# A change to a kernel

A Trainium2 kernel in raw Bass. Each change is traced through the code before it is run; then its result is given, and at the end why.

## The inputs

From the reference program:

~~~python
D_MODEL = 1024
BATCH = 1
SEQ = 512
DEPTH = 1
DEC_BATCH = 8
DEC_SEQ = 1
PAST_LEN = 4096
PAGE_SIZE = 128
CHUNK = 128
A_HEADS = 8
A_HEAD_DIM = D_MODEL // A_HEADS
A_WIDTH = A_HEADS * A_HEAD_DIM
B_HEAD_DIM = 64
B_HEADS = D_MODEL // B_HEAD_DIM
B_WIDTH = B_HEADS * B_HEAD_DIM
W_LORA = 64
A_LORA = 64
G_LORA = 128
SHIFT_WIDTH = 3 * B_WIDTH + W_LORA + A_LORA + G_LORA
OFF_U = 0
OFF_V = A_WIDTH
OFF_SHIFT = 2 * A_WIDTH
OFF_GATE_A = OFF_SHIFT + SHIFT_WIDTH
OFF_GATE_B = OFF_GATE_A + D_MODEL
IN_COLS = OFF_GATE_B + D_MODEL
N_GROUPS = 4
EXPERTS_PER_GROUP = 8
N_EXPERTS = N_GROUPS * EXPERTS_PER_GROUP
TOP_K = 2
D_EXPERT = 256
RMS_EPS = 1e-6
LN_EPS = 1e-5
GN_EPS = 64e-5
kernel_name = 'hybrid_sgu_rwkv7_hmoe_step'
~~~

The reference program's inputs, by name, type and shape:

~~~text
x_prompt: float32 [1, 512, 1024]
x_sample: float32 [8, 1, 1024]
state_wkv: float32 [1, 8, 16, 64, 64]
state_shift: float32 [1, 8, 3328]
norm_mix_w: float32 [1, 1024]
w_in: float32 [1, 1024, 7424]
sgu_ln_w: float32 [1, 8, 128]
sgu_ln_b: float32 [1, 8, 128]
sgu_w_s: float32 [1, 8, 128, 128]
sgu_b: float32 [1, 8, 128]
rwkv_mu: float32 [1, 3328]
w_lora_up: float32 [1, 64, 1024]
w_bias: float32 [1, 1024]
a_lora_up: float32 [1, 64, 1024]
a_bias: float32 [1, 1024]
g_lora_up: float32 [1, 128, 1024]
k_k: float32 [1, 1024]
k_a: float32 [1, 1024]
r_k: float32 [1, 16, 64]
lnx_w: float32 [1, 16, 64]
lnx_b: float32 [1, 16, 64]
proj_a: float32 [1, 1024, 1024]
proj_b: float32 [1, 1024, 1024]
w_out: float32 [1, 1024, 1024]
norm_ffn_w: float32 [1, 1024]
router_group: float32 [1, 1024, 4]
router_group_bias: float32 [1, 4]
router_expert: float32 [1, 1024, 32]
router_expert_bias: float32 [1, 32]
moe_w_gate: float32 [1, 32, 1024, 256]
moe_w_up: float32 [1, 32, 1024, 256]
moe_w_down: float32 [1, 32, 256, 1024]
norm_final_w: float32 [1024]
~~~

## The kernel

This version passes the check below. Parts that the changes do not touch are left out, as marked.

~~~python
import math
from contextlib import ExitStack
import concourse.bass as bass
from concourse import mybir
F32 = mybir.dt.float32
I32 = mybir.dt.int32
ALU = mybir.AluOpType
ACT = mybir.ActivationFunctionType
AX = mybir.AxisListType
P = 128
D = 1024
NK = D // P
TP = 512
TS = 8
T = TP + TS
# ... lines 16 to 24 left out
OFF_V = D
OFF_SHIFT = 2 * D
SHIFT = 3 * D + 256
NSH = SHIFT // P
OFF_GA = OFF_SHIFT + SHIFT
OFF_GB = OFF_GA + D
NE = 32
# ... lines 32 to 39 stand in the diff
VEC = {name: (n * NP, NSH if name == "rwkv_mu" else NP) for n, name in enumerate(VEC_NAMES)}
NVEC = (len(VEC_NAMES) - 1) * NP + NSH
class Steps:
    def __init__(self, eng, sem, base=0):
        self.eng, self.sem, self.n, self.base = eng, sem, 0, base
    def did(self, ins):
        ins.then_inc(self.sem, 1)
        self.n += 1
    def wait(self):
        self.eng.wait_ge(self.sem, self.base + self.n)
# ... lines 50 to 58 left out
    for _ in range(3):
        step.did(eng.tensor_tensor(t, y, y, ALU.mult))
        step.wait()
        step.did(eng.scalar_tensor_tensor(out=t, in0=t, scalar=-0.5, in1=x, op0=ALU.mult, op1=ALU.mult))
        step.wait()
        step.did(eng.scalar_tensor_tensor(out=y, in0=t, scalar=1.5, in1=y, op0=ALU.add, op1=ALU.mult))
# ... lines 65 to 70 left out
    start, rows = VEC[name]
    return m.vecs[:, start:start + rows]
def open_phase(nc):
    ctx, sems = ExitStack(), []
    def sem(name):
        sems.append(nc.alloc_semaphore(name))
        return sems[-1]
# ... lines 78 to 81 left out
    return ctx, (lambda n, s, d=F32: ctx.enter_context(nc.sbuf_tensor(n, s, d))), \
        (lambda n, s, d=F32: ctx.enter_context(nc.psum_tensor(n, s, d))), sem
def constants(eng, m, step, s_ident):
    def select(view, op, base, pattern, cm, fill):
        step.wait()
        step.did(eng.affine_select(out=view, in_=view, compare_op=op, fill=fill, base=base,
                                   pattern=pattern, channel_multiplier=cm))
# ... lines 89 to 97 left out
    eng.sem_inc(s_ident, 1)
# ... lines 99 to 102 left out
    for half in range(2):
        rows = m.causal[HD * half:HD * (half + 1), :]
# ... lines 105 to 117 left out
def phase_tokens(nc, m, a):
    ctx, sb, ps, sem = open_phase(nc)
    with ctx:
        x = sb("x_tok", [P, NT + 1, D])
        sq = sb("x_sq", [P, D])
        rows = sb("vec_rows", [P, P])
# ... lines 124 to 126 left out
        half = sb("x_half", [P, NT + 1])
# ... lines 128 to 130 left out
        s_x = [sem(f"t_x{j}") for j in range(NT + 1)]
# ... lines 132 to 135 left out
        block = ctx.enter_context(nc.Block())
        @block.gpsimd
        def _(eng):
            constants(eng, m, Steps(eng, s_const), s_ident)
        @block.sync
        def _(eng):
            for j in range(NT):
                eng.dma_start(x[:, j, :], a["x_prompt"][0, j * P:(j + 1) * P, :]).then_inc(s_x[j], 16)
            eng.dma_start(x[0:TS, NT, :], a["x_sample"][:, 0, :]).then_inc(s_x[NT], 16)
        @block.scalar
        def _(eng):
            for name, (start, n) in VEC.items():
                ap = m.flat[name]
                eng.dma_start(rows[start:start + n, :], ap.rearrange("(r c) -> r c", c=P)).then_inc(s_vec, 16)
            eng.dma_start(shift_rows[:, :], a["state_shift"][0]).then_inc(s_shift, 16)
            eng.wait_ge(s_zero, 1)
            for j in range(NT + 1):
                n = P if j < NT else TS
                eng.wait_ge(s_x[j], 16)
                if j:
                    eng.wait_ge(s_sq, j)
                eng.activation(sq[0:n, :], x[0:n, j, :], ACT.Square, accum_out=ms[0:n, j:j + 1]).then_inc(s_sq, 1)
        @block.vector
        def _(eng):
# ... lines 160 to 165 left out
            eng.tensor_scalar(ms[:, :], ms[:, :], 1.0 / D, RMS_EPS, ALU.mult, ALU.add).then_inc(s_ms, 1)
# ... lines 167 to 180 left out
        def _(eng):
            eng.wait_ge(s_ident, 1)
            eng.wait_ge(s_vec, 16 * len(VEC))
            eng.transpose(psv[:, 0:NVEC], rows[0:NVEC, :], m.ident[0:NVEC, 0:NVEC]).then_inc(s_vt, 1)
# ... lines 185 to 188 left out
            for j in range(NT + 1):
                n = P if j < NT else TS
                eng.wait_ge(s_scaled, j + 1)
                for h in range(2):
                    if j >= 2:
                        eng.wait_ge(s_xe, 2 * (j - 2) + h + 1)
                    for k in range(4):
                        kk = 4 * h + k
# ... lines 197 to 203 left out
    step.did(eng.scalar_tensor_tensor(out=out, in0=diff[:, :], scalar=mu, in1=cols[:, 1:T + 1],
                                      op0=ALU.mult, op1=ALU.add))
# ... lines 206 to 214 left out
def phase_lora_inputs(nc, m, a):
    ctx, sb, ps, sem = open_phase(nc)
    with ctx:
# ... lines 218 to 227 left out
        s_p, s_e, s_step, s_xs, s_t = (sem("l_" + n) for n in ("p", "e", "step", "xs", "t"))
        block = ctx.enter_context(nc.Block())
        @block.sync
        def _(eng):
            for n in range(2):
                at = OFF_SHIFT + 3 * D + n * P
                eng.dma_start(w[:, n], w_cols(a["w_in"], slice(at, at + P))).then_inc(s_w[n], 16)
            eng.dma_start(ws[:, :, :], a["sgu_w_s"][0].rearrange("h t s -> t h s")).then_inc(s_ws, 16)
        @block.gpsimd
        def _(eng):
            eng.wait_ge(s_ws, 16)
            eng.affine_select(out=ws[:, :, :], in_=ws[:, :, :], compare_op=ALU.is_ge, fill=0.0, base=0,
                              pattern=[[0, NP], [-1, P]], channel_multiplier=1).then_inc(s_wm, 1)
        @block.tensor
        def _(eng):
            for n in range(2):
                eng.wait_ge(s_w[n], 16)
                project(eng, psp[:, n], w[:, n], m.xT).then_inc(s_p, 1)
            eng.wait_ge(s_wm, 1)
            for h in range(NP):
                last = eng.transpose(psw[:, h // 4, (h % 4) * P:(h % 4 + 1) * P], ws[:, h, :], m.ident[:, :])
            last.then_inc(s_wt, 1)
            eng.wait_ge(s_we, 1)
            eng.matmul(ps0[:, 0:NP], m.ones[0:1, :], m.wst[0:1, :, 0], start=True, stop=True).then_inc(s_wt, 1)
        @block.scalar
        def _(eng):
            for n in range(2):
                eng.wait_ge(s_p, n + 1)
                eng.activation(split(cols[:, n, 1:T + 1]), halves(psp[:, n]), ACT.Copy).then_inc(s_e, 1)
            eng.wait_ge(s_xs, 1)
            eng.activation(m.lora_in[0:HD, :], xs[0:HD, 0, :], ACT.Tanh)
            eng.activation(m.lora_in[HD:P, :], xs[HD:P, 0, :], ACT.Copy)
            eng.wait_ge(s_xs, 2)
            eng.activation(m.gate_in[:, :], xs[:, 1, :], ACT.Tanh, scale=0.5).then_inc(s_t, 1)
# ... lines 262 to 283 left out
    ctx, sb, ps, sem = open_phase(nc)
# ... lines 285 to 307 left out
        block = ctx.enter_context(nc.Block())
# ... lines 309 to 442 left out
def phase_chunks(nc, m, a):
    ctx, sb, ps, sem = open_phase(nc)
    with ctx:
# ... lines 446 to 454 left out
        X = sb("ck_X", [P, NP, P])
# ... lines 456 to 464 left out
        s_eo, s_tb, s_nt, s_w, s_xz, s_rhs, s_u, s_y, s_s = \
# ... lines 466 to 469 left out
        block = ctx.enter_context(nc.Block())
# ... lines 471 to 726 left out
        def _(eng):
            eng.wait_ge(s_sto, G)
            eng.dma_start(a["new_wkv_prompt"][0, 0].rearrange("(n e) i j -> i n e j", e=2),
                          sto[:, :, :].rearrange("i n (e j) -> i n e j", e=2)).then_inc(s_out, 16)
            eng.wait_ge(s_out, 16)
def phase_sample_vectors(nc, m, a):
    ctx, sb, ps, sem = open_phase(nc)
    with ctx:
        tok = sb("sv_tok", [TS, 6, D])
        sh = sb("sv_sh", [3 * NSH, 3, P])
        pst = ps("sv_ps", [P, 6, 512])
        psh = ps("sv_psh", [P, 512])
        s_w, s_t, s_e, s_h, s_he, s_out, s_q = (sem("v_" + n) for n in ("w", "t", "e", "h", "he", "out", "q"))
        block = ctx.enter_context(nc.Block())
        @block.scalar
        def _(eng):
            eng.activation(m.lw_sample[:, :, :], m.lw_sample[:, :, :], ACT.Exp).then_inc(s_w, 1)
            for n in range(6):
                eng.wait_ge(s_t, n + 1)
                eng.activation(tok[:, n, :].rearrange("b (h c) -> b h c", h=2), pst[0:TS, 2 * (n % 3):2 * (n % 3) + 2, :],
                               ACT.Copy).then_inc(s_e, 1)
# ... lines 748 to 762 left out
        def _(eng):
            eng.wait_ge(s_h, 1)
            eng.tensor_copy(sh[:, :, :], psh[0:3 * NSH, 0:3 * P].rearrange("r (n c) -> r n c", n=3)).then_inc(s_he, 1)
        @block.sync
        def _(eng):
            eng.wait_ge(s_he, 1)
            eng.dma_start(a["new_shift_prompt"][0, 0].rearrange("(c p) -> c p", p=P), sh[0:NSH, 0, :]).then_inc(s_out, 16)
            eng.dma_start(a["new_shift_sample"][0, 0:2].rearrange("t (c p) -> (t c) p", p=P), sh[NSH:3 * NSH, 0, :]).then_inc(s_out, 16)
            for n in range(1, 3):
                eng.dma_start(a["new_shift_sample"][0, 3 * n - 1:3 * n + 2].rearrange("t (c p) -> (t c) p", p=P), sh[:, n, :])\
                   .then_inc(s_out, 16)
            eng.wait_ge(s_e, 6)
            eng.dma_start(m.d_sample.rearrange("n b c -> b n c"), tok[:, :, :]).then_inc(s_q, 16)
            eng.wait_ge(s_q, 16)
            eng.dma_start(m.sv[:, :, :], m.d_sample.rearrange("n b (h j) -> (b h) n j", j=HD)).then_inc(m.s_sv, 16)
            eng.wait_ge(s_out, 64)
def phase_gating(nc, m, a):
    ctx, sb, ps, sem = open_phase(nc)
    with ctx:
# ... lines 782 to 786 left out
        gu = sb("uv_gu", [P, T])
# ... lines 788 to 793 left out
        half = sb("uv_half", [P, NT + 1])
        pause = sb("uv_pause", [P, 1])
        gate = sb("uv_gate", [P, T])
# ... lines 797 to 802 left out
        pst = ps("uv_pst", [P, 512])
# ... lines 804 to 813 left out
        block = ctx.enter_context(nc.Block())
# ... lines 815 to 954 left out
        def _(eng):
# ... lines 956 to 959 left out
            r, wd, k, v, aa, b = (m.sv[:, n, :] for n in range(6))
# ... lines 961 to 981 left out
            eng.sem_inc(s_sdone, 1)
# ... lines 983 to 985 left out
            eng.sem_inc(s_y, 1)
def load_merge(eng, m, a, slot, c):
    for n, src in enumerate((w_cols(a["w_in"], bass.ds(c * P + OFF_GA, P)), w_cols(a["w_in"], bass.ds(c * P + OFF_GB, P)),
                             w_cols(a["proj_a"], bass.ds(c * P, P)), w_cols(a["proj_b"], bass.ds(c * P, P)))):
        eng.dma_start(m.w_merge[:, slot, n], src).then_inc(m.s_merge[slot], 16)
def phase_head_norm(nc, m, a):
    ctx, sb, ps, sem = open_phase(nc)
    with ctx:
# ... lines 994 to 997 left out
        psg = ps("hn_psg", [P, 2, 512])
        s_w = [sem("h_w0"), sem("h_w1")]
        (s_m, s_g, s_v, s_yc, s_sq, s_var, s_gate) = \
            (sem("h_" + n) for n in ("m", "g", "v", "yc", "sq", "var", "gate"))
        block = ctx.enter_context(nc.Block())
        @block.sync
        def _(eng):
            def load(slot, p):
                eng.dma_start(gl[:, slot, :], a["g_lora_up"][0, :, bass.ds(p * P, P)]).then_inc(s_w[slot], 16)
            for slot in range(2):
                load(slot, slot)
            for slot in range(2):
                load_merge(eng, m, a, slot, slot)
            with eng.Fori(1, NP // 2) as i:
                for slot in range(2):
                    eng.wait_ge(s_g, i * 2 + (slot - 1))
                    load(slot, i * 2 + slot)
        @block.tensor
        def _(eng):
            with eng.Fori(0, NP // 2) as i:
# ... lines 1018 to 1024 left out
                for x in range(2):
                    p = i * 2 + x
                    eng.wait_ge(s_w[x], i * 16 + 16)
                    eng.wait_ge(s_gate, p + 1)
# ... lines 1029 to 1039 left out
        def _(eng):
            eng.sem_inc(s_gate, 1)
            with eng.Fori(0, NP // 2) as i:
                for x in range(2):
                    p = i * 2 + x
                    eng.wait_ge(s_yc, p + 2)
                    eng.activation(sq[:, x, :], m.yb[:, bass.ds(p, 1), :].rearrange("p a t -> p (a t)"), ACT.Square)\
                       .then_inc(s_sq, 1)
                    eng.wait_ge(s_g, p + 1)
                    eng.activation(split(m.og[:, bass.ds(p, 1), :].rearrange("p a t -> p (a t)")), halves(psg), ACT.Copy)\
                       .then_inc(s_gate, 1)
        @block.vector
        def _(eng):
            for s in (s_yc, s_var):
                eng.sem_inc(s, 1)
# ... lines 1055 to 1067 left out
def phase_merge(nc, m, a):
    ctx, sb, ps, sem = open_phase(nc)
    with ctx:
# ... lines 1071 to 1076 left out
        s_g, s_t, s_mg, s_yb, s_step, s_ln, s_rs = (sem("m_" + n) for n in ("g", "t", "mg", "yb", "step", "ln", "rs"))
        block = ctx.enter_context(nc.Block())
        @block.sync
        def _(eng):
            eng.dma_start(m.w_out_lo, a["w_out"][0, 0:NK // 2 * P].rearrange("(k p) c -> p k c", p=P)).then_inc(m.s_w_out, 16)
            with eng.Fori(1, NP // 2) as i:
                for slot in range(2):
                    eng.wait_ge(s_p[3], i * 2 + (slot - 1))
                    load_merge(eng, m, a, slot, i * 2 + slot)
        @block.tensor
        def _(eng):
            with eng.Fori(0, NP // 2) as i:
                for x in range(2):
                    c = i * 2 + x
                    eng.wait_ge(s_w[x], i * 64 + 64)
                    for n, src in enumerate((m.xT, m.xT, m.ya, m.yb)):
                        if n < 2:
                            eng.wait_ge(s_g, c * 2 + n + 1)
                        else:
                            eng.wait_ge(s_t, c * 2 + n - 1)
                        if n == 3:
                            eng.wait_ge(s_yb, NP)
                        project(eng, psn[n], w[:, x, n], src).then_inc(s_p[n], 1)
        @block.scalar
        def _(eng):
            eng.sem_inc(s_g, 2)
# ... lines 1103 to 1109 left out
            with eng.Fori(0, NP // 2) as i:
                for x in range(2):
                    c = i * 2 + x
                    for n in range(2):
                        eng.wait_ge(s_p[n], c + 1)
                        eng.wait_ge(s_t, c * 2 + n + 1)
                        eng.activation(split(g[:, n, :]), halves(psn[n]), ACT.Sigmoid).then_inc(s_g, 1)
        @block.vector
        def _(eng):
            eng.sem_inc(s_t, 2)
            for h in range(2):
                eng.wait_ge(s_rs, h + 1)
                with eng.Fori(h * NP // 2, (h + 1) * NP // 2) as p:
# ... lines 1123 to 1133 left out
                    eng.scalar_tensor_tensor(out=at(m.yb), in0=at(m.yb), scalar=col("lnx_b"), in1=at(m.og),
                                             op0=ALU.add, op1=ALU.mult).then_inc(s_yb, 1)
            with eng.Fori(0, NP // 2) as i:
                for x in range(2):
                    c = i * 2 + x
                    for n in range(2):
                        eng.wait_ge(s_g, c * 2 + n + 3)
                        eng.wait_ge(s_p[2 + n], c + 1)
                        eng.tensor_tensor(split(t[:, n, :]), halves(psn[2 + n]), split(g[:, n, :]), ALU.mult).then_inc(s_t, 1)
                    eng.wait_ge(s_t, c * 2 + 4)
# ... lines 1144 to 1146 left out
def load_gate_up(eng, m, a, x, expert):
    for n, src in enumerate((a["moe_w_gate"], a["moe_w_up"])):
        eng.dma_start(m.wgu[x][:, :, n * DE:(n + 1) * DE],
                      src[0, bass.ds(expert, 1)].rearrange("a (k p) f -> p (a k) f", p=P)).then_inc(m.s_gate_up[x], 16)
# ... lines 1151 to 1153 left out
def phase_residual(nc, m, a):
    ctx, sb, ps, sem = open_phase(nc)
    with ctx:
        x2 = sb("rs_x2", [P, NT + 1, D])
        w_hi = sb("rs_w", [P, NK // 2, D])
        rt = sb("rs_rt", [P, NK, NG + NE])
        rb = sb("rs_rb", [P, NG + NE])
        gf = sb("rs_gf", [P, D])
        xn = sb("rs_xn", [P, 2, D])
        xnT = sb("rs_xnT", [P, NK, T])
# ... lines 1164 to 1170 stand in the diff
        s_x = [sem(f"o_in{j}") for j in range(NT + 1)]
        s_tok = [sem(f"o_tok{n}") for n in range(2)]
        (s_w, s_rt, s_o, s_x2, s_sq, s_ms, s_xn, s_t, s_te, s_r, s_lg, s_zero, s_fill, s_tab, s_step) = \
            (sem("o_" + n) for n in ("w", "rt", "o", "x2", "sq", "ms", "xn", "t", "te", "r", "lg",
                                     "zero", "fill", "tab", "step"))
        rows = [P] * NT + [TS]
        block = ctx.enter_context(nc.Block())
        @block.sync
        def _(eng):
            eng.dma_start(w_hi[:, :, :], a["w_out"][0, NK // 2 * P:D].rearrange("(k p) c -> p k c", p=P)).then_inc(s_w, 16)
            for j in range(NT):
                eng.dma_start(x2[:, j, :], a["x_prompt"][0, j * P:(j + 1) * P, :]).then_inc(s_x[j], 16)
            eng.dma_start(x2[0:TS, NT, :], a["x_sample"][:, 0, :]).then_inc(s_x[NT], 16)
            eng.dma_start(gf[:, :], a["norm_ffn_w"].partition_broadcast(P).rearrange("p l d -> p (l d)")).then_inc(s_rt, 16)
            eng.dma_start(rt[:, :, 0:NG], a["router_group"][0].rearrange("(k p) c -> p k c", p=P)).then_inc(s_rt, 16)
            eng.dma_start(rt[:, :, NG:NG + NE], a["router_expert"][0].rearrange("(k p) c -> p k c", p=P)).then_inc(s_rt, 16)
# ... lines 1187 to 1195 left out
            eng.dma_start(m.d_table.rearrange("(p n) c -> p (n c)", p=P), fill[:, :]).then_inc(s_tab, 16)
            for j, n in enumerate(rows):
                eng.wait_ge(s_xn, j + 1)
                eng.dma_start(m.d_tok[j * P:j * P + n, :], xn[0:n, j % 2, :]).then_inc(s_tok[j % 2], 16)
# ... lines 1200 to 1206 left out
        def _(eng):
            eng.memset(fill[:, :], NOBODY).then_inc(s_fill, 1)
        @block.tensor
        def _(eng):
# ... lines 1211 to 1222 left out
            def turn(j, n):
                eng.wait_ge(s_xn, j + 1)
                for h in range(2):
                    if j:
                        eng.wait_ge(s_te, 2 * (j - 1) + h + 1)
                    for k in range(4):
                        last = eng.transpose(pst[:, h, k * n:(k + 1) * n], xn[0:n, j % 2, (4 * h + k) * P:(4 * h + k + 1) * P],
                                             m.ident[0:n, 0:n])
                    last.then_inc(s_t, 1)
# ... lines 1232 to 1238 left out
            for j, n in enumerate(rows):
                eng.wait_ge(s_te, 2 * j + 2)
# ... lines 1241 to 1245 left out
        def _(eng):
            eng.wait_ge(s_zero, 1)
            for j, n in enumerate(rows):
                eng.wait_ge(s_x2, j + 1)
                if j >= 2:
                    eng.wait_ge(s_t, 2 * (j - 1))
                    eng.wait_ge(s_tok[j % 2], 16 * (j // 2))
                eng.activation(xn[0:n, j % 2, :], x2[0:n, j, :], ACT.Square, accum_out=ms[0:n, j:j + 1]).then_inc(s_sq, 1)
        @block.vector
        def _(eng):
# ... lines 1256 to 1258 left out
            def add(j, n):
                eng.wait_ge(s_x[j], 16)
# ... lines 1261 to 1263 left out
            def evacuate(j, n):
                for h in range(2):
                    eng.wait_ge(s_t, 2 * j + h + 1)
                    eng.tensor_copy(xnT[:, 4 * h:4 * h + 4, j * P:j * P + n],
                                    pst[:, h, 0:4 * n].rearrange("p (k t) -> p k t", t=n)).then_inc(s_te, 1)
            eng.wait_ge(s_rt, 80)
            for j, n in enumerate(rows):
# ... lines 1271 to 1273 left out
                eng.tensor_scalar(ms[:, col], ms[:, col], 1.0 / D, RMS_EPS, ALU.mult, ALU.add).then_inc(s_ms, 1)
# ... lines 1275 to 1286 left out
def phase_route(nc, m, a):
    ctx, sb, ps, sem = open_phase(nc)
    NTT = NT + 1
    with ctx:
        mx = sb("ro_mx", [P, NTT])
# ... lines 1292 to 1298 left out
        le = sb("ro_le", [P, NTT, EG])
        e_oh = sb("ro_eoh", [P, 2, NTT, EG])
        top = sb("ro_top", [P, 2, NTT])
        oh = sb("ro_oh", [P, 2, NTT, NE])
        member = sb("ro_member", [P, NTT, NE])
        base = sb("ro_base", [P, NE])
        slot = sb("ro_slot", [P, NTT, NE])
# ... lines 1306 to 1335 stand in the diff
                out = psr[0:n, j * NE:(j + 1) * NE]
                for i in range(j):
                    eng.matmul(out, m.ones[:, 0:n], member[:, i, :], start=(i == 0), stop=False)
                eng.matmul(out, m.below[0:n, 0:n], member[0:n, j, :], start=(j == 0), stop=True)
# ... lines 1340 to 1352 stand in the diff
                step.did(ins)
                step.wait()
            def first_max(src, width, best, out, scratch):
                full = [P, NTT, width]
                do(eng.tensor_reduce(best, src, AX.X, ALU.max))
                do(eng.tensor_tensor(scratch, src, best.unsqueeze(2).to_broadcast(full), ALU.is_ge))
                do(eng.tensor_tensor(scratch, scratch, pr[:, EG - width:EG].unsqueeze(1).to_broadcast(full), ALU.mult))
                do(eng.tensor_reduce(mx[:, :], scratch, AX.X, ALU.max))
                do(eng.tensor_tensor(out, scratch, mx[:, :].unsqueeze(2).to_broadcast(full), ALU.is_equal))
            eng.wait_ge(s_io, 1)
            gl = m.logits[:, :, 0:NG]
            first_max(gl, NG, pg[:, :], g_oh[:, :, :], q4[:, :, :])
            eng.tensor_tensor(gx[:, :, :], gl, pg[:, :].unsqueeze(2).to_broadcast([P, NTT, NG]), ALU.subtract).then_inc(s_d, 1)
# ... lines 1366 to 1377 left out
            eng.sem_inc(s_e, 1)
# ... lines 1379 to 1385 left out
            eng.sem_inc(s_m, 1)
            eng.wait_ge(s_x, 2)
            do(eng.tensor_reduce(pg[:, :], gx[:, :, :], AX.X, ALU.add))
            do(eng.scalar_tensor_tensor(out=pg[:, :], in0=top[:, 1, :], scalar=1.0, in1=pg[:, :], op0=ALU.add, op1=ALU.mult))
            do(eng.reciprocal(m.weight[:, 0, :], pg[:, :]))
            do(eng.tensor_tensor(m.weight[:, 1, :], m.weight[:, 0, :], top[:, 1, :], ALU.mult))
            eng.wait_ge(s_pc, 1)
            rank = psr[:, 0:NTT * NE].rearrange("p (t e) -> p t e", e=NE)
# ... lines 1394 to 1404 stand in the diff
                do(eng.tensor_tensor(over[:, :, :], slot[:, :, :], oh[:, c], ALU.mult))
# ... lines 1406 to 1442 stand in the diff
            eng.dma_start(m.gain[:, :], a["norm_final_w"].partition_broadcast(P)).then_inc(m.s_x2, 16)
# ... lines 1444 to 1595 stand in the diff
    with ctx:
        x2 = m.x2
        y = sb("fi_y", [P, NT + 1, 2, D])
        gf = m.gain
        ms = sb("fi_ms", [P, NT + 1])
        rstd = sb("fi_rstd", [P, NT + 1])
        half = sb("fi_half", [P, NT + 1])
        sq = sb("fi_sq", [P, 2, D])
        s_y = [sem(f"f_y{j}") for j in range(NT + 1)]
        s_x, s_sq, s_ms, s_rs, s_o, s_out, s_zero, s_step = \
            (sem("f_" + n) for n in ("x", "sq", "ms", "rs", "o", "out", "zero", "step"))
        rows = [P] * NT + [TS]
        block = ctx.enter_context(nc.Block())
# ... lines 1609 to 1615 stand in the diff
                eng.dma_start(dst, x2[0:n, j, :]).then_inc(s_out, 16)
            eng.wait_ge(s_out, 16 * (NT + 1))
        @block.vector
        def _(eng):
            step = Steps(eng, s_step)
            eng.memset(ms[:, :], 1.0).then_inc(s_zero, 1)
            eng.wait_ge(m.s_x2, 16 * (NT + 2))
            for j, n in enumerate(rows):
                eng.wait_ge(s_y[j], 16)
# ... lines 1625 to 1627 left out
                eng.scalar_tensor_tensor(out=x2[0:n, j, :], in0=y[0:n, j, 1, :], scalar=m.weight[0:n, 1, j:j + 1],
                                         in1=x2[0:n, j, :], op0=ALU.mult, op1=ALU.add).then_inc(s_x, 1)
            eng.wait_ge(s_sq, NT + 1)
            eng.tensor_scalar(ms[:, :], ms[:, :], 1.0 / D, RMS_EPS, ALU.mult, ALU.add).then_inc(s_ms, 1)
# ... lines 1632 to 1637 left out
        def _(eng):
            eng.wait_ge(s_zero, 1)
            for j, n in enumerate(rows):
                eng.wait_ge(s_x, j + 1)
                if j >= 2:
                    eng.wait_ge(s_sq, j - 1)
                eng.activation(sq[0:n, j % 2, :], x2[0:n, j, :], ACT.Square, accum_out=ms[0:n, j:j + 1]).then_inc(s_sq, 1)
# ... lines 1645 to 1652 left out
    pass
def build(nc, a):
    m = Memory()
    m.flat = {name: a[name].rearrange("l h d -> (l h d)" if name in ("r_k", "lnx_w", "lnx_b") else "l d -> (l d)")
              for name in VEC_NAMES}
    m.d_sample = nc.dram_tensor("d_sample", (6, TS, D), F32, kind="Internal").ap()
# ... lines 1659 to 1666 stand in the diff
    whole, sb = scope()
    with whole:
        m.s_sv = whole.enter_context(nc.semaphore("s_sv"))
        m.s_merge = [whole.enter_context(nc.semaphore(f"s_merge{x}")) for x in range(2)]
        m.s_x2 = whole.enter_context(nc.semaphore("s_x2"))
        m.s_w_out = whole.enter_context(nc.semaphore("s_w_out"))
        m.s_gate_up = [whole.enter_context(nc.semaphore(f"s_gate_up{x}")) for x in range(XG)]
        m.s_down = [whole.enter_context(nc.semaphore(f"s_down{x}")) for x in range(XG)]
        m.ident, m.headones, m.causal, m.below, m.ones, m.level1t = \
            (sb(n, [P, P]) for n in ("ident", "headones", "causal", "below", "ones", "level1t"))
        m.levels = sb("levels", [P, 1 + len(LEVELS), P])
        m.vecs = sb("vecs", [P, NVEC])
        m.shift_prev = sb("shift_prev", [P, NSH, TS])
        m.shift_last = sb("shift_last", [P, TS + 1, NSH])
        m.half_bias = sb("half_bias", [P, 2, NP])
        m.lw_sample = sb("lw_sample", [P, NP, TS])
# ... lines 1683 to 1688 stand in the diff
            m.gate_in = sb("gate_in", [P, T])
            m.sv = sb("sv", [P, 6, HD])
            m.wst = sb("wst", [P, NP, P])
            m.w00 = sb("w00", [P, NP])
            wide = [sb(n, [P, NK * T]) for n in ("xT", "bonus_all", "r_all")]
            m.xT, m.bonus, m.r = (t.rearrange("p (k t) -> p k t", t=T) for t in wide)
            m.w_out_lo = wide[2][:, 0:NK // 2 * D].rearrange("p (k c) -> p k c", c=D)
# ... lines 1696 to 1705 left out
            late, sb = scope()
            with late:
                m.mg = sb("mg", [P, NP, T])
                branches, sb = scope()
                m.ya = sb("ya", [P, NP, T])
                state, sb = scope()
                with state:
                    m.S = sb("S", [P, HD, HD])
                    phase_gating(nc, m, a)
                m.yb, m.og = (branches.enter_context(nc.sbuf_tensor(n, [P, NP, T], F32)) for n in ("yb", "og"))
# ... lines 1716 to 1719 left out
                m.wd = late.enter_context(nc.sbuf_tensor("wd", [P, XG, DE // P, D], F32))
                m.wgu.append(late.enter_context(nc.sbuf_tensor("wgu_last", [P, NK, 2 * DE], F32)))
# ... lines 1722 to 1741 left out
~~~

## The check

Each version is built for the chip and then run in the instruction-level simulator with its race detector on. The run must end, and the outputs must be finite and agree with the reference within bounds. A version can fail by a data race, a semaphore race, a deadlock, NaN or inf, wrong values, a read of memory that it has not written, or a refusal by the build. The simulator fills memory that was never written with NaN and refuses most reads of bytes that still belong to an earlier tile. The race detector takes semaphore waits and drains, with what follows from them, as order. Queue order serves between TensorE's matmuls and transposes, except in the row-tile case below; on another engine it does not order a compute instruction's write after an earlier compute instruction's read, whatever the distance. It also counts as data races, when nothing orders them, two engines on one PSUM bank and 32-partition quadrant, reads included; two matmuls from different row tiles of one tiling mode into one bank and quadrant; and two Pool instructions in which different Q7 cores both read or both write the same 16 partitions, the cores being counted from each operand's start partition. A wait on an engine's compute instruction covers its earlier compute instructions. Most reads of SBUF or PSUM bytes last written under another tensor's name are refused, padding included.

## Change 1, to the kernel above

~~~diff
--- before.py
+++ after.py
@@ -32,8 +32,12 @@
 NG = 4
 EG = NE // NG
 DE = 256
-CAP = P
-ROUNDS = -(-T // CAP)
+CAP = P // 2
+XG = 4
+EXTRA = 2 * T // CAP
+BLOCKS = NE + EXTRA
+PASSES_MAX = BLOCKS // XG
+LISTS = BLOCKS + XG
 DECAY = -math.exp(-0.5)
 RMS_EPS, LN_EPS, GN_EPS = 1e-6, 1e-5, 64e-5
 VEC_NAMES = ("norm_mix_w", "w_bias", "a_bias", "k_k", "k_a", "r_k", "lnx_w", "lnx_b", "norm_ffn_w", "rwkv_mu")
@@ -1164,7 +1168,7 @@
         ms = sb("rs_ms", [P, NT + 1])
         rstd = sb("rs_rstd", [P, NT + 1])
         half = sb("rs_half", [P, NT + 1])
-        fill = sb("rs_fill", [P, 2 * (ROUNDS + 1) * NE * CAP // P], I32)
+        fill = sb("rs_fill", [P, 4 * LISTS * CAP // P], I32)
         pso = [ps(f"rs_pso{n}", [P, 2, 512]) for n in range(2)]
         pst = ps("rs_pst", [P, 2, 512])
         psr = ps("rs_psr", [P, 512])
@@ -1306,30 +1310,41 @@
         over = sb("ro_over", [P, NTT, NE])
         ssum = sb("ro_ssum", [P, 2, NTT])
         pos = sb("ro_pos", [P, 2, NTT], I32)
-        value = sb("ro_value", [P, 2, NTT, 2], I32)
-        cnt = sb("ro_cnt", [P, 2])
+        value = sb("ro_value", [P, 2, NTT, 4], I32)
+        total = sb("ro_total", [P, 1], I32)
+        block = sb("ro_block", [P, NTT, NE], I32)
+        need = sb("ro_need", [P, NE], I32)
+        extra = sb("ro_extra", [P, NE])
+        end = sb("ro_end", [P, NE])
+        late = sb("ro_late", [P, NE])
+        nth = sb("ro_nth", [P, EXTRA])
+        past = sb("ro_past", [P, EXTRA, NE])
+        owner = sb("ro_owner", [P, EXTRA])
         psr = ps("ro_ps", [P, 512])
         psc = ps("ro_psc", [P, 512])
         (s_step, s_io, s_d, s_x, s_m, s_pc, s_val, s_pos, s_sc, s_e) = \
             (sem("g_" + n) for n in ("step", "io", "d", "x", "m", "pc", "val", "pos", "sc", "e"))
         rows = [P] * NT + [TS]
-        block = ctx.enter_context(nc.Block())
-        @block.gpsimd
+        code = ctx.enter_context(nc.Block())
+        @code.gpsimd
         def _(eng):
             for n in range(EG):
                 eng.memset(pr[:, n:n + 1], float(EG - n))
-            eng.iota(base[:, :], [[CAP, NE]], base=0, channel_multiplier=0, allow_small_or_imprecise_dtypes=True).then_inc(s_io, 1)
+            eng.iota(nth[:, :], [[1, EXTRA]], base=0, channel_multiplier=0, allow_small_or_imprecise_dtypes=True)
+            eng.iota(m.block_expert[:, 0:NE], [[1, NE]], base=0, channel_multiplier=0)
+            eng.iota(base[:, :], [[1, NE]], base=0, channel_multiplier=0, allow_small_or_imprecise_dtypes=True).then_inc(s_io, 1)
             for c in range(2):
-                for n in range(2):
-                    eng.iota(value[:, c, :, n], [[P, NTT]], base=n * c * T, channel_multiplier=1).then_inc(s_val, 1)
+                eng.iota(value[:, c, :, 0], [[P, NTT]], base=0, channel_multiplier=1).then_inc(s_val, 1)
+                for n in range(3):
+                    eng.iota(value[:, c, :, 1 + n], [[2 * P, NTT]], base=2 * c * T + n % 2, channel_multiplier=2).then_inc(s_val, 1)
             eng.wait_ge(s_pos, 1)
-            eng.wait_ge(s_val, 4)
+            eng.wait_ge(s_val, 8)
             for j, n in enumerate(rows):
                 for c in range(2):
                     eng.indirect_dma_start(out=m.d_table, out_offset=bass.IndirectOffsetOnAxis(ap=pos[0:n, c, j:j + 1], axis=0),
                                            in_=value[0:n, c, j, :], in_offset=None).then_inc(s_sc, 16)
             eng.wait_ge(s_sc, 16 * 2 * NTT)
-        @block.tensor
+        @code.tensor
         def _(eng):
             eng.wait_ge(s_m, 1)
             for j, n in enumerate(rows):
@@ -1340,13 +1355,13 @@
             for j, n in enumerate(rows):
                 last = eng.matmul(psc[:, 0:NE], m.ones[0:n, :], member[0:n, j, :], start=(j == 0), stop=(j == NT))
             last.then_inc(s_pc, 1)
-        @block.scalar
+        @code.scalar
         def _(eng):
             eng.wait_ge(s_d, 1)
             eng.activation(gx[:, :, :], gx[:, :, :], ACT.Exp).then_inc(s_x, 1)
             eng.wait_ge(s_e, 1)
             eng.activation(top[:, 1, :], top[:, 1, :], ACT.Exp).then_inc(s_x, 1)
-        @block.vector
+        @code.vector
         def _(eng):
             step = Steps(eng, s_step)
             def do(ins):
@@ -1394,11 +1409,20 @@
             do(eng.memset(slot[:, :, :], 0.0))
             do(eng.tensor_copy(slot[:, 0:NT, :], rank[:, 0:NT, :]))
             do(eng.tensor_copy(slot[0:TS, NT, :], rank[0:TS, NT, :]))
-            do(eng.tensor_scalar(over[:, :, :], slot[:, :, :], float(CAP), None, ALU.is_ge))
-            for n in range(2, ROUNDS):
-                do(eng.scalar_tensor_tensor(out=over[:, :, :], in0=slot[:, :, :], scalar=float(n * CAP), in1=over[:, :, :],
-                                            op0=ALU.is_ge, op1=ALU.add))
-            do(eng.scalar_tensor_tensor(out=slot[:, :, :], in0=over[:, :, :], scalar=float((NE - 1) * CAP), in1=slot[:, :, :],
+            do(eng.tensor_copy(block[:, :, :], slot[:, :, :]))
+            do(eng.tensor_scalar(block[:, :, :], block[:, :, :], CAP.bit_length() - 1, None, ALU.logical_shift_right))
+            do(eng.tensor_scalar(need[:, :], psc[:, 0:NE], float(CAP - 1), None, ALU.add))
+            do(eng.tensor_scalar(need[:, :], need[:, :], CAP.bit_length() - 1, None, ALU.logical_shift_right))
+            do(eng.tensor_scalar(extra[:, :], need[:, :], -1.0, 0.0, ALU.add, ALU.max))
+            do(eng.tensor_tensor_scan(end[:, :], m.ones[:, 0:NE], extra[:, :], 0.0, ALU.mult, ALU.add))
+            do(eng.scalar_tensor_tensor(out=late[:, :], in0=end[:, :], scalar=float(NE - 1), in1=extra[:, :],
+                                        op0=ALU.add, op1=ALU.subtract))
+            do(eng.tensor_tensor(late[:, :], late[:, :], base[:, :], ALU.subtract))
+            do(eng.tensor_scalar(over[:, :, :], block[:, :, :], 1.0, None, ALU.min))
+            do(eng.tensor_tensor(over[:, :, :], over[:, :, :], late[:, :].unsqueeze(1).to_broadcast([P, NTT, NE]), ALU.mult))
+            do(eng.scalar_tensor_tensor(out=slot[:, :, :], in0=slot[:, :, :], scalar=float(LISTS), in1=over[:, :, :],
+                                        op0=ALU.mult, op1=ALU.add))
+            do(eng.scalar_tensor_tensor(out=slot[:, :, :], in0=block[:, :, :], scalar=float(1 - CAP * LISTS), in1=slot[:, :, :],
                                         op0=ALU.mult, op1=ALU.add))
             do(eng.tensor_tensor(slot[:, :, :], slot[:, :, :], base[:, :].unsqueeze(1).to_broadcast([P, NTT, NE]), ALU.add))
             for c in range(2):
@@ -1406,37 +1430,41 @@
                 do(eng.tensor_reduce(ssum[:, c, :], over[:, :, :], AX.X, ALU.add))
             do(eng.tensor_copy(pos[:, :, :], ssum[:, :, :]))
             eng.sem_inc(s_pos, 1)
-            do(eng.tensor_reduce(cnt[:, 0:1], psc[:, 0:NE], AX.X, ALU.max))
-            do(eng.memset(cnt[:, 1:2], float(NE // XG)))
-            for n in range(1, ROUNDS):
-                do(eng.tensor_scalar(mx[:, 0:1], cnt[:, 0:1], float(n * CAP), float(NE // XG), ALU.is_gt, ALU.mult))
-                do(eng.tensor_tensor(cnt[:, 1:2], cnt[:, 1:2], mx[:, 0:1], ALU.add))
-            do(eng.tensor_copy(m.passes[:, 0:1], cnt[:, 1:2]))
-            do(eng.tensor_scalar(cnt[:, 1:2], cnt[:, 1:2], float(XG) / NE, None, ALU.mult))
-            do(eng.tensor_copy(m.passes[:, 1:2], cnt[:, 1:2]))
-XG = 4
+            do(eng.tensor_tensor(past[:, :, :], end[:, :].unsqueeze(1).to_broadcast([P, EXTRA, NE]),
+                                 nth[:, :].unsqueeze(2).to_broadcast([P, EXTRA, NE]), ALU.is_le))
+            do(eng.tensor_reduce(owner[:, :], past[:, :, :], AX.X, ALU.add))
+            do(eng.tensor_scalar(m.block_expert[:, NE:BLOCKS], owner[:, :], float(NE - 1), None, ALU.min))
+            do(eng.tensor_scalar(total[:, :], end[:, NE - 1:NE], float(NE + XG - 1), None, ALU.add))
+            do(eng.tensor_scalar(m.passes[:, 0:1], total[:, :], XG.bit_length() - 1, None, ALU.logical_shift_right))
 def phase_experts(nc, m, a):
     ctx, sb, ps, sem = open_phase(nc)
     with ctx:
-        idx = sb("ex_idx", [P, 2, XG, 2], I32)
-        xg = sb("ex_xg", [P, XG, D])
+        idx_all = sb("ex_idx_all", [P, LISTS, 4], I32)
+        gidx_all = sb("ex_gidx_all", [P, LISTS // 2], I32)
+        sidx_all = sb("ex_sidx_all", [P, LISTS], I32)
+        gidx = sb("ex_gidx", [P, XG // 2], I32)
+        sidx = sb("ex_sidx", [P, XG], I32)
+        xg = sb("ex_xg", [P, XG // 2, D])
         xgT = sb("ex_xgT", [P, 2, NK, P])
-        sg = sb("ex_sg", [P, 2, DE])
-        hT = sb("ex_hT", [P, 2, DE // P, P])
-        yo = sb("ex_yo", [P, 2, D])
+        sg = sb("ex_sg", [P, 2, P])
+        hT = sb("ex_hT", [P, 2, DE // P, CAP])
+        yo = sb("ex_yo", [P, 2, D // 2])
         pst = ps("ex_pst", [P, 2, 512])
         psg = [ps(f"ex_psg{n}", [P, 512]) for n in range(2)]
         psh = ps("ex_psh", [P, 512])
-        psd = ps("ex_psd", [P, 2, 512])
-        s_x = [sem(f"e_x{n}") for n in range(XG)]
+        psd = [ps(f"ex_psd{n}", [P, 512]) for n in range(2)]
+        s_x = [sem(f"e_x{n}") for n in range(XG // 2)]
         s_y = [sem(f"e_y{n}") for n in range(2)]
-        (s_idx, s_t, s_te, s_gu, s_sg, s_h, s_ht, s_hte, s_d, s_ya, s_yb, s_xz, s_gate) = \
-            (sem("e_" + n) for n in ("idx", "t", "te", "gu", "sg", "h", "ht", "hte", "d", "ya", "yb", "xz", "gate"))
+        (s_idx, s_t, s_te, s_gu, s_sg, s_h, s_ht, s_hte, s_d, s_yo, s_xz, s_list, s_now) = \
+            (sem("e_" + n) for n in ("idx", "t", "te", "gu", "sg", "h", "ht", "hte", "d", "yo", "xz", "list", "now"))
+        halves_of = (slice(0, CAP), slice(CAP, P))
         block = ctx.enter_context(nc.Block())
         def passes(eng):
-            return eng.value_load(m.passes[0:1, 0:1], min_val=NE // XG, max_val=ROUNDS * NE // XG)
+            return eng.value_load(m.passes[0:1, 0:1], min_val=NE // XG, max_val=PASSES_MAX)
         @block.sync
         def _(eng):
+            for rows in halves_of:
+                eng.dma_start(idx_all[rows, :, :], m.d_table.rearrange("(s n) c -> s n c", s=CAP)).then_inc(s_idx, 16)
             for j in range(NT + 1):
                 r = P if j < NT else TS
                 eng.dma_start(m.x2[0:r, j, :], m.d_x2[j * P:j * P + r, :]).then_inc(m.s_x2, 16)
@@ -1444,152 +1472,153 @@
             n = passes(eng)
             with eng.Fori(1, n) as q:
                 for x in range(XG):
-                    e = (q % (NE // XG)) * XG + x
+                    e = eng.value_load(m.block_expert[0:1, bass.ds(q * XG + x, 1)], min_val=0, max_val=NE - 1)
                     eng.wait_ge(s_gu, q * XG + (x + 1))
                     load_gate_up(eng, m, a, x, e)
                     eng.wait_ge(s_d, q * XG + (x + 1))
                     load_down(eng, m, a, x, e)
         @block.gpsimd
         def _(eng):
-            def list_of(n, buf):
-                eng.dma_start(idx[:, buf], m.d_table[bass.ds(n * (XG * CAP), XG * CAP), :].rearrange("(x s) c -> s x c", s=CAP))\
-                   .then_inc(s_idx, 16)
-            def gather(buf, x):
-                eng.indirect_dma_start(out=xg[:, x, :], out_offset=None, in_=m.d_tok,
-                                       in_offset=bass.IndirectOffsetOnAxis(ap=idx[:, buf, x, 0:1], axis=0),
-                                       bounds_check=T - 1, oob_is_err=False).then_inc(s_x[x], 16)
+            def gather(j):
+                eng.indirect_dma_start(out=xg[:, j, :], out_offset=None, in_=m.d_tok,
+                                       in_offset=bass.IndirectOffsetOnAxis(ap=gidx[:, j:j + 1], axis=0),
+                                       bounds_check=T - 1, oob_is_err=False).then_inc(s_x[j], 16)
             n = passes(eng)
-            list_of(0, 0)
             eng.wait_ge(s_xz, 1)
             for x in range(2):
                 eng.dma_start(yo[0:1, x, 0:P], m.ident[0:1, :]).then_inc(s_y[x], 16)
-            eng.wait_ge(s_idx, 16)
-            for x in range(XG):
-                gather(0, x)
-            with eng.Fori(0, n, 2) as q:
-                for buf in range(2):
-                    for x in range(2):
-                        eng.wait_ge(s_y[x], q * (8 * XG) + (buf * 8 * XG + 16))
-                    list_of(q + (buf + 1), 1 - buf)
-                    for x in range(XG):
-                        k = q * XG + (buf * XG + x)
-                        eng.wait_ge(s_ya, k + 2)
-                        eng.wait_ge(s_yb, k + 2)
-                        eng.sem_inc(s_gate, 1)
-                        eng.indirect_dma_start(out=m.d_y2, out_offset=bass.IndirectOffsetOnAxis(ap=idx[:, buf, x, 1:2], axis=0),
-                                               in_=yo[:, x % 2, :], in_offset=None, bounds_check=2 * T - 1, oob_is_err=False)\
+            eng.wait_ge(s_idx, 32)
+            for half, rows in enumerate(halves_of):
+                eng.tensor_copy(gidx[rows, :], idx_all[rows, half:half + XG:2, 0]).then_inc(s_now, 1)
+            eng.wait_ge(s_now, 2)
+            for j in range(XG // 2):
+                gather(j)
+            for half, rows in enumerate(halves_of):
+                eng.tensor_copy(gidx_all[rows, :], idx_all[rows, half::2, 0]).then_inc(s_list, 1)
+                eng.tensor_copy(sidx_all[rows, :], idx_all[rows, :, 1 + half]).then_inc(s_list, 1)
+            eng.wait_ge(s_list, 4)
+            with eng.Fori(0, n) as q:
+                for x in range(2):
+                    eng.wait_ge(s_y[x], q * 32 + 16)
+                for j in range(XG // 2):
+                    eng.wait_ge(s_x[j], q * 16 + 16)
+                eng.tensor_copy(gidx[:, :], gidx_all[:, bass.ds(q * 2 + 2, 2)]).then_inc(s_now, 1)
+                eng.tensor_copy(sidx[:, :], sidx_all[:, bass.ds(q * XG, XG)]).then_inc(s_now, 1)
+                eng.wait_ge(s_now, q * 2 + 4)
+                for j in range(XG // 2):
+                    eng.wait_ge(s_t, q * 2 + (j + 1))
+                    gather(j)
+                    for x in (2 * j, 2 * j + 1):
+                        eng.wait_ge(s_yo, q * XG + (x + 3))
+                        eng.indirect_dma_start(out=m.d_y2, out_offset=bass.IndirectOffsetOnAxis(ap=sidx[:, x:x + 1], axis=0),
+                                               in_=yo[:, x % 2, :], in_offset=None, bounds_check=4 * T - 1, oob_is_err=False)\
                            .then_inc(s_y[x % 2], 16)
-                        if x == 0:
-                            eng.wait_ge(s_idx, q * 16 + (buf + 2) * 16)
-                            eng.sem_inc(s_gate, 1)
-                        gather(1 - buf, x)
-            for x in range(XG):
-                eng.wait_ge(s_x[x], n * 16 + 16)
+            for j in range(XG // 2):
+                eng.wait_ge(s_x[j], n * 16 + 16)
             for x in range(2):
-                eng.wait_ge(s_y[x], n * (8 * XG) + 16)
+                eng.wait_ge(s_y[x], n * 32 + 16)
         @block.tensor
         def _(eng):
             eng.sem_inc(s_gu, XG)
             eng.sem_inc(s_d, XG)
             n = passes(eng)
-            def turn(q, x):
-                eng.wait_ge(s_x[x], q * 16 + 16)
-                eng.wait_ge(s_te, (q * XG + x) * 2 + 2)
+            def turn(q, j):
+                eng.wait_ge(s_x[j], q * 16 + 16)
+                eng.wait_ge(s_te, q * 4 + (2 * j + 2))
                 for kk in range(NK):
-                    last = eng.transpose(pst[:, kk // 4, (kk % 4) * P:(kk % 4 + 1) * P], xg[:, x, kk * P:(kk + 1) * P],
+                    last = eng.transpose(pst[:, kk // 4, (kk % 4) * P:(kk % 4 + 1) * P], xg[:, j, kk * P:(kk + 1) * P],
                                          m.ident[:, :])
                 last.then_inc(s_t, 1)
             turn(0, 0)
             with eng.Fori(0, n) as q:
                 def gate_up(x):
                     k = q * XG + x
-                    eng.wait_ge(s_te, k * 2 + 4)
+                    if x % 2 == 0:
+                        eng.wait_ge(s_te, q * 4 + (x + 4))
                     eng.wait_ge(m.s_gate_up[x], q * 32 + 32)
                     eng.wait_ge(s_h, k + 1)
+                    w = m.wgu[x].rearrange("p k (n h f) -> p k n h f", n=2, h=2)
                     for kk in range(NK):
-                        last = eng.matmul(psg[x % 2][:, :], xgT[:, x % 2, kk, :], m.wgu[x][:, kk, :],
-                                          start=(kk == 0), stop=(kk == NK - 1))
+                        for h, rows in enumerate(halves_of):
+                            last = eng.matmul(psg[x % 2][rows, 0:DE].rearrange("s (n f) -> s n f", n=2),
+                                              xgT[:, x // 2, kk, halves_of[x % 2]], w[:, kk, :, h, :],
+                                              start=(kk == 0), stop=(kk == NK - 1))
                     last.then_inc(s_gu, 1)
                 def turn_h(x):
                     k = q * XG + x
                     eng.wait_ge(s_h, k + 3)
                     eng.wait_ge(s_hte, k + 1)
-                    for kk in range(DE // P):
-                        last = eng.transpose(psh[:, kk * P:(kk + 1) * P], sg[:, x % 2, kk * P:(kk + 1) * P], m.ident[:, :])
-                    last.then_inc(s_ht, 1)
+                    eng.transpose(psh[:, 0:P], sg[:, x % 2, :], m.ident[:, :]).then_inc(s_ht, 1)
                 def down(x):
                     k = q * XG + x
                     eng.wait_ge(s_hte, k + 2)
                     eng.wait_ge(m.s_down[x], q * 16 + 16)
-                    eng.wait_ge(s_ya, k + 1)
-                    eng.wait_ge(s_yb, k + 1)
-                    for h in range(2):
-                        for kk in range(DE // P):
-                            last = eng.matmul(psd[:, h, :], hT[:, x % 2, kk, :], m.wd[:, x, kk, h * 512:(h + 1) * 512],
+                    eng.wait_ge(s_yo, k + 1)
+                    for kk in range(DE // P):
+                        for h, rows in enumerate(halves_of):
+                            last = eng.matmul(psd[x % 2][rows, :], hT[:, x % 2, kk, :], m.wd[:, x, kk, h * 512:(h + 1) * 512],
                                               start=(kk == 0), stop=(kk == DE // P - 1))
                     last.then_inc(s_d, 1)
-                for x in range(XG):
-                    gate_up(x)
-                    if x < XG - 1:
-                        turn(q, x + 1)
-                    if x:
-                        down(x - 1)
-                    turn_h(x)
+                gate_up(0)
+                turn(q, 1)
+                turn_h(0)
+                gate_up(1)
+                down(0)
+                turn_h(1)
+                gate_up(2)
                 turn(q + 1, 0)
-                down(XG - 1)
+                down(1)
+                turn_h(2)
+                gate_up(3)
+                down(2)
+                turn_h(3)
+                down(3)
         @block.scalar
         def _(eng):
             eng.sem_inc(s_te, 1)
             eng.sem_inc(s_hte, 1)
-            eng.sem_inc(s_ya, 1)
             n = passes(eng)
-            def rows(q, x):
-                eng.wait_ge(s_t, q * XG + (x + 1))
-                eng.activation(xgT[:, x % 2, 0:4, :], pst[:, 0, :].rearrange("p (k s) -> p k s", s=P), ACT.Copy).then_inc(s_te, 1)
+            def rows(q, j):
+                eng.wait_ge(s_t, q * 2 + (j + 1))
+                eng.activation(xgT[:, j, 0:4, :], pst[:, 0, :].rearrange("p (k s) -> p k s", s=P), ACT.Copy).then_inc(s_te, 1)
+            rows(0, 0)
+            with eng.Fori(0, n) as q:
+                for x in range(XG):
+                    k = q * XG + x
+                    eng.wait_ge(s_gu, k + (XG + 1))
+                    eng.activation(sg[:, x % 2, :], psg[x % 2][:, 0:P], ACT.Silu).then_inc(s_sg, 1)
+                    if x == 0:
+                        rows(q, 1)
+                    if x == 2:
+                        rows(q + 1, 0)
+                    eng.wait_ge(s_ht, k + 1)
+                    eng.activation(hT[:, x % 2, :, :], psh[:, 0:P].rearrange("p (k s) -> p k s", s=CAP), ACT.Copy).then_inc(s_hte, 1)
+        @block.vector
+        def _(eng):
+            eng.sem_inc(s_te, 1)
+            eng.sem_inc(s_h, 2)
+            eng.sem_inc(s_yo, 2)
+            eng.memset(xg[:, :, :], 0.0).then_inc(s_xz, 1)
+            n = passes(eng)
+            def rows(q, j):
+                eng.wait_ge(s_t, q * 2 + (j + 1))
+                eng.tensor_copy(xgT[:, j, 4:8, :], pst[:, 1, :].rearrange("p (k s) -> p k s", s=P)).then_inc(s_te, 1)
             rows(0, 0)
             with eng.Fori(0, n) as q:
                 def out(x):
                     k = q * XG + x
                     eng.wait_ge(s_d, k + (XG + 1))
-                    eng.wait_ge(s_y[x % 2], q * (8 * XG) + (x // 2 + 1) * 16)
-                    eng.activation(yo[:, x % 2, 0:512], psd[:, 0, :], ACT.Copy).then_inc(s_ya, 1)
+                    eng.wait_ge(s_y[x % 2], q * 32 + (x // 2 + 1) * 16)
+                    eng.tensor_copy(yo[:, x % 2, :], psd[x % 2][:, :]).then_inc(s_yo, 1)
                 for x in range(XG):
-                    k = q * XG + x
-                    eng.wait_ge(s_gu, k + (XG + 1))
-                    eng.activation(sg[:, x % 2, :], psg[x % 2][:, 0:DE], ACT.Silu).then_inc(s_sg, 1)
-                    if x < XG - 1:
-                        rows(q, x + 1)
+                    eng.wait_ge(s_sg, q * XG + (x + 1))
+                    eng.tensor_tensor(sg[:, x % 2, :], psg[x % 2][:, P:2 * P], sg[:, x % 2, :], ALU.mult).then_inc(s_h, 1)
+                    if x == 0:
+                        rows(q, 1)
+                    if x == 2:
+                        rows(q + 1, 0)
                     if x:
                         out(x - 1)
-                    eng.wait_ge(s_ht, k + 1)
-                    eng.activation(hT[:, x % 2], psh[:, 0:DE].rearrange("p (k s) -> p k s", s=P), ACT.Copy).then_inc(s_hte, 1)
-                rows(q + 1, 0)
-                out(XG - 1)
-        @block.vector
-        def _(eng):
-            eng.sem_inc(s_te, 1)
-            eng.sem_inc(s_h, 2)
-            eng.sem_inc(s_yb, 1)
-            eng.memset(xg[:, :, :], 0.0).then_inc(s_xz, 1)
-            n = passes(eng)
-            def rows(q, x):
-                eng.wait_ge(s_t, q * XG + (x + 1))
-                eng.tensor_copy(xgT[:, x % 2, 4:8, :], pst[:, 1, :].rearrange("p (k s) -> p k s", s=P)).then_inc(s_te, 1)
-            rows(0, 0)
-            with eng.Fori(0, n) as q:
-                def out(x):
-                    k = q * XG + x
-                    eng.wait_ge(s_d, k + (XG + 1))
-                    eng.wait_ge(s_y[x % 2], q * (8 * XG) + (x // 2 + 1) * 16)
-                    eng.tensor_copy(yo[:, x % 2, 512:D], psd[:, 1, :]).then_inc(s_yb, 1)
-                for x in range(XG):
-                    eng.wait_ge(s_sg, q * XG + (x + 1))
-                    eng.tensor_tensor(sg[:, x % 2, :], psg[x % 2][:, DE:2 * DE], sg[:, x % 2, :], ALU.mult).then_inc(s_h, 1)
-                    if x < XG - 1:
-                        rows(q, x + 1)
-                    if x:
-                        out(x - 1)
-                rows(q + 1, 0)
                 out(XG - 1)
 def phase_final(nc, m, a):
     ctx, sb, ps, sem = open_phase(nc)
@@ -1609,7 +1638,7 @@
         @block.sync
         def _(eng):
             for j, n in enumerate(rows):
-                eng.dma_start(y[0:n, j], m.d_y2.rearrange("(c t) d -> t c d", c=2)[j * P:j * P + n]).then_inc(s_y[j], 16)
+                eng.dma_start(y[0:n, j], m.d_y2.rearrange("(c t h) d -> t c (h d)", c=2, h=2)[j * P:j * P + n]).then_inc(s_y[j], 16)
             for j, n in enumerate(rows):
                 eng.wait_ge(s_o, j + 1)
                 dst = a["y_prompt"][0, j * P:(j + 1) * P, :] if j < NT else a["y_sample"][:, 0, :]
@@ -1659,8 +1688,8 @@
     m.d_y = nc.dram_tensor("d_y", (TS, D), F32, kind="Internal").ap()
     m.d_tok = nc.dram_tensor("d_tok", (T, D), F32, kind="Internal").ap()
     m.d_x2 = nc.dram_tensor("d_x2", (T, D), F32, kind="Internal").ap()
-    m.d_table = nc.dram_tensor("d_table", ((ROUNDS + 1) * NE * CAP, 2), I32, kind="Internal").ap()
-    m.d_y2 = nc.dram_tensor("d_y2", (2 * T, D), F32, kind="Internal").ap()
+    m.d_table = nc.dram_tensor("d_table", (LISTS * CAP, 4), I32, kind="Internal").ap()
+    m.d_y2 = nc.dram_tensor("d_y2", (4 * T, D // 2), F32, kind="Internal").ap()
     def scope():
         ctx = ExitStack()
         return ctx, lambda name, shape, dt=F32: ctx.enter_context(nc.sbuf_tensor(name, shape, dt))
@@ -1683,6 +1712,7 @@
         m.logits = sb("logits", [P, NT + 1, NG + NE])
         m.weight = sb("weight", [P, 2, NT + 1])
         m.passes = sb("passes", [P, 2], I32)
+        m.block_expert = sb("block_expert", [P, BLOCKS], I32)
         mixer, sb = scope()
         with mixer:
             m.lora_in = sb("lora_in", [P, T])
~~~

### Trace

1. Hunks.
- Constants: CAP=64, XG=4, EXTRA=1040//64=16, BLOCKS=48, PASSES_MAX=12, LISTS=52.
- `fill`: [128, 4·52·64/128=104] I32.
- Route buffers: `value` gets 4 columns. New are `total`, `block`, `need` (I32) and `extra`, `end`, `late`, `nth`, `past`, `owner`. Pool iotas write `nth`, `m.block_expert[:,0:32]`, `base`=e and `value`; `s_val` is waited at 8.
- `block` decorators renamed to `code`.
- Vector slot arithmetic rewritten with shifts and a scan.
- `passes` and `block_expert[:,32:48]` computed. Experts phase rewritten: `idx_all`, `gidx`, `sidx`, pair gathers, column-tiled matmuls, `psd[2]`, semaphores `s_yo`, `s_list`, `s_now`. `s_gate` is removed.
- Final load uses a new view of `d_y2`.
- `d_table` is (3328,4), `d_y2` is (2080,512), and `block_expert` is added.

2. Sizes. `d_table` holds 13312 words = 128·104, which matches `fill`. PSUM in experts: `pst` 2, `psg` 2, `psh` 1, `psd` 2, so 7 banks. SBUF in experts shrinks (`xg` and `yo` halved). `past` adds 2 KiB in route.

3. Slot index. With rank r and b = r>>6: pos = 52r + min(b,1)·late + b(1−3328) + e = 52(r−64b) + b + [b≥1]·late + e, where late = end+31−extra−e.
- For b=0 the list is e. For b=1 it is 32 + (end−extra), the exclusive prefix.
- The load `(s n) c -> s n c` with s=64 uses row s·52+n, the same layout.
- Σextra ≤ 16, so the list is at most 47. All values are below 2^24.
- `owner[m]` counts experts with end ≤ m, which is the owner of extra block m, clamped to 31.
- passes = (end+35)>>2 lies in 8..12.
- `psc` is read after `wait_ge(s_pc, 1)`, whose increment sits on the last matmul.
- `nth` and `block_expert[:,0:32]` precede the `s_io` iota, and a wait on that instruction covers them.

4. Operand legality in route. The shifts are I32 to I32. The adds of an F32 source into I32 have no bit operation mixed in. The scan's SBUF inputs both start at partition 0. No instruction takes two PSUM inputs. The Trainium skill does not say how the builder treats an integer shift immediate.

5. `value` columns: token t; 2cT+2t; 2cT+2t+1; a spare copy. There are 2·4=8 increments of `s_val`. Row (c·T+t)·2+h matches `(c t h) d`. The iotas on columns 1..3 start at partition 0, so the same Q7 cores write the same partitions.

6. Pool copies of the index lists. `idx_all` is written by two DMAs, and `wait_ge(s_idx, 32)` needs both in full.
- `gidx[rows,:] <- idx_all[rows, half:half+4:2, 0]`: the first copy touches partitions 0..63, the second 64..127. Counted from each operand's start, both use cores 0..3, on disjoint partitions.
- `gidx_all` and `sidx_all` copies have the same starts per half. The upper-half reads of `idx_all` all start at 64, so the cores agree across instructions.
- In the loop, `gidx[:, :]` is written from partition 0, so partitions 64..79 go to core 4 rather than core 0. Is that write ordered after the earlier one? `wait_ge(s_now, 2)` closes it.
- `gidx_all` and `sidx_all` are read only after `wait_ge(s_list, 4)`.

7. Overwrite of `gidx` and `sidx` on trip q.
- `s_x[j] >= 16q+16` means the q+1 gathers issued so far into slot j are complete. Each slot has one gather in flight, since a new gather waits on `s_t`, which follows the previous gather.
- `s_y[x] >= 32q+16` is the primer DMA plus two scatters per earlier trip.
- `s_now` reaches 2q+4 only after both copies.
- Last trip, q=11: `ds(24,2)` fits 26 and `ds(44,4)` fits 52.

8. `xg` reuse. The turns run (0,0), (0,1), (1,0), …, so turn(q,j) brings `s_t` to 2q+j+1. The gather into `xg[:,j]` waits for exactly that value. `xg` is memset before `s_xz`, so skipped out-of-bounds rows hold zeros or older tokens.

9. `s_te` starts at 2 and gains 2 per `rows`.
- turn(q,j) is turn m=2q+j and waits 2m+2, meaning rows m−1 is done on both engines. Rows m cannot increment before turn m, so the count is unambiguous.
- gate_up(0) waits 4q+4 (rows 2q) and gate_up(2) waits 4q+6 (rows 2q+1). Odd x follows in PE order.
- rows(q,1) overwrites `xgT[:,1]`, which gate_up(2) and gate_up(3) of trip q−1 read. turn(q,1) is later on PE, and the wait on `s_t` covers them.
- rows(q+1,0) follows turn(q+1,0), issued after gate_up(1).
- Scalar reads bank 0 of `pst` and Vector reads bank 1.

10. `psg`. Each matmul has a stationary operand [128,64] and writes partitions 0..63 or 64..127.
- The Trainium skill, "PSUM — Partial Sum Buffer", states that groups in different quadrants of one bank are independent and that column tiles may share a bank. Both `start` flags are therefore safe.
- Columns 0:128 hold gate and 128:256 hold up, for feature half h.
- `s_h >= k+1` (start 2) means mult k−2 finished, and with it silu k−2.
- Silu k waits `s_gu >= k+5`, and the mult waits `s_sg >= k+1`, so Scalar and Vector never overlap on the bank.
- Silu k overwrites `sg`, which turn_h(k−2) read earlier on PE than gate_up k, so `s_gu` covers it.

11. `psh` and `hT`.
- The transpose gives [f, (h s)], and the view `p (k s)` with s=64 makes k=h, matching `wd[:,x,kk]`.
- turn_h waits for mult k (`k+3`) and for copy k−1 (`s_hte >= k+1`).
- Copy k overwrites the slot read by down(k−2), which precedes turn_h(k) on PE.

12. `psd` and `yo`.
- down k waits `s_yo >= k+1` (start 2), meaning out k−2 is done on that bank.
- out x=0 waits 32q+16, and x=2 waits 32q+32, the scatter of x=0 on this trip.
- The scatter waits `s_yo >= k+3`, which is out k.
- Partitions 64..127 carry columns 512:1024 and use `idx_all[..., 2]`, row +1.
- NOBODY rows rely on the bounds check at 4T−1 = 2079. NOBODY's value is left out.
- Final waits: `s_x` 16n+16 and `s_y` 32n+16 match the counts.

13. Deadlock, trip 0.
- PE turn(1,0) needs the second gather(0), which Pool issues after `s_t>=1`.
- Pool then waits out0 and out1. out0 needs down(0) and Vector mult1. out1 needs down(1), which follows turn(1,0), and Vector rows(1,0).
- The second gather(1) comes after scatter 1 and is first needed by turn(1,1).
- out2 needs scatter 0, already issued. No cycle appears.

14. Weights. Sync at trip q waits `s_gu >= 4q+x+1`. With start 4 that is gate_up k−4, and `s_d` works likewise. The trip-0 loads are left out; lists 0..3 are experts 0..3, as before. `value_load` at a register offset inside `Fori` reads index ≤47 of 48. It runs four times per body, and the Trainium skill does not say whether registers or this form suffice.

15. Removed waits. The `s_gate` increments had no printed waiter. The `s_ya`/`s_yb` pair is replaced by `s_yo`, and the per-trip `s_idx` wait by the single wait at 32.

16. No fault follows from the printed lines. The riskiest new access is the Pool rewrite of `gidx`, with changed core numbering and gathers still reading it. `wait_ge(s_now, 2)` and `wait_ge(s_x[j], q * 16 + 16)` close it. The remaining risk is a build refusal of a new instruction form (dynamic `value_load`). The forecast is a pass.

Verdict before the run: it passes the check (chance of passing: 62 in 100).

### Result

The version failed with a data race.

~~~text
RaceCondition: Serialization hazard (Pool instruction with Q7 core 4 reading SBUF partitions 64-79 then Pool instruction with Q7 core 0 reading SBUF partitions 64-79): the earlier instruction completes at semaphore $113 >= 16 and engine Pool has only waited for $113 >= 0 when the current instruction issues; two Q7 cores both reading, or both writing, the same 16 SBUF partitions at the same time can corrupt data and hang the Pool engine (seen on trn2 hardware). Make the Pool engine wait for the earlier instruction's completion before it issues the current one.
Earlier instruction:
I-4175 :  PL DMACopy out=[dt.float32@ex_xg_set:[[2048, 128], [1, 1024]]] in=[dt.float32@d_tok_set:[[1024, 520], [1, 1024]], dt.int32@ex_gidx_set:[[2, 128], [1, 1]], R[Pool_val_519_4173]] queue=qPoolDynamic mode=Copy oob_is_err=False cce_op=AluOpType.bypass single_packet=False ant_dge_precooked=False  update:S[e_x0]+=16
Current instruction:
I-4181 :  PL TensorCopy out=[dt.int32@ex_gidx_all_set+1664:[[26, 64], [1, 26]]] in=[dt.int32@ex_idx_all_set+13316:[[208, 64], [8, 26]]]  update:S[e_list]++1
~~~

## Trying a fix

I-4175 is the opening `gather(0)`. It reads `gidx[:, 0:1]` from partition 0, so core 4 takes partitions 64-79, and it completes at `e_x0` 16. I-4181 is the `gidx_all` copy with `half` 1: offset 1664 = 64·26 and 13316 = 64·208 + 4, so both operands start at partition 64 and core 0 reads 64-79. Pool had waited for 0 of the gather's count. `wait_ge(s_now, 2)` precedes the gathers and closes only copy-then-gather; the change placed these copies after both gathers. The upper `sidx_all` copy and `gather(1)` have the same slip. The upper-half copies and the full-width gathers need a completion wait between them. Issuing the gathers after the existing `wait_ge(s_list, 4)` supplies it for all pairs without a new wait.

~~~diff
--- before.py
+++ after.py
@@ -1492,10 +1492,10 @@
                 eng.tensor_copy(gidx[rows, :], idx_all[rows, half:half + XG:2, 0]).then_inc(s_now, 1)
             eng.wait_ge(s_now, 2)
-            for j in range(XG // 2):
-                gather(j)
             for half, rows in enumerate(halves_of):
                 eng.tensor_copy(gidx_all[rows, :], idx_all[rows, half::2, 0]).then_inc(s_list, 1)
                 eng.tensor_copy(sidx_all[rows, :], idx_all[rows, :, 1 + half]).then_inc(s_list, 1)
             eng.wait_ge(s_list, 4)
+            for j in range(XG // 2):
+                gather(j)
             with eng.Fori(0, n) as q:
                 for x in range(2):
~~~

All upper-half copies finish before the first gather, and every later Pool access to an index buffer starts at partition 0, so cores and partitions then agree. The loop waits `s_x` before rewriting `gidx`. No count, buffer or semaphore total moves, and PE's `turn(0, 0)` merely waits for the later gather, so no cycle arises. The main risk is a second fault in the loop or the column-tiled matmuls, which the simulator had not reached. Chance of passing: 77 in 100.

The patched version passed the check.

The run confirms that putting the gathers after `wait_ge(s_list, 4)` removes the race and that no second fault shows in the check; the patched version was not run on a chip. This is a cure: every upper-half copy completes before a full-width gather is issued. It gives up the overlap of the two opening gathers with the list copies, the `half=0` ones included, whose cores already agreed. The rest of the change stays.

## Why change 1 failed

The rule comes from the check's description and the message: two Pool instructions with no completion wait or drain between them may not have different Q7 cores both reading, or both writing, the same 16 partitions. Cores are counted from each operand's start partition, and the tensors need not be the same. The `half=0` copies start at partition 0, so their cores match the gather's.

The kernel before the change had no Pool copies in this phase, and its gathers and scatters took index and data operands from partition 0. A chip is exposed too: the hazard is real on trn2, where it can corrupt data and hang Pool.

The trace in hindsight. Step 6 went wrong: "The upper-half reads of `idx_all` all start at 64, so the cores agree across instructions." It compared only readers of one tensor, assuming that the conflict needs a shared buffer. It also never counted the Q7 cores with which the gather reads SBUF through its index operand; steps 7 and 16 treated that read only as one to finish before `gidx` is overwritten. Step 6 had even noted that core 4 and core 0 both map to partitions 64..79, but tested that for writes only.

Step 16 is false in "No fault follows from the printed lines". The two waits it cites order the rewrite of `gidx` in the loop. One stands before the gathers and the other after the copies, so neither separates this pair. The patched version needed no new wait, only the gathers on the other side of `wait_ge(s_list, 4)`.

To carry over. When a change adds or moves a Pool instruction, count its cores from each operand's start partition and compare them with those of every Pool instruction still in flight on the same partitions, whatever the tensor and including the index operand of an indirect DMA. Where different cores both read, or both write, the same 16 partitions, find the completion wait or drain between the two.
